# A change to a kernel

A Trainium2 kernel in raw Bass. Each change is traced through the code before it is run; then its result is given, and at the end why.

## The inputs

From the reference program:

~~~python
D_MODEL = 1024
BATCH = 1
SEQ = 256
DEPTH = 2
D_FF = ((8 * D_MODEL // 3 + 127) // 128) * 128
FFN_HALF = 0.5
N_SUB = 3
ML_HEADS = 4
ML_QK = D_MODEL // 2
ML_V = D_MODEL
ML_DK = ML_QK // ML_HEADS
ML_DV = ML_V // ML_HEADS
ML_CHUNK = 64
ML_IN = 2 * ML_QK + 2 * ML_V + 2 * ML_HEADS
MB_EXPAND = 2
MB_DI = MB_EXPAND * D_MODEL
MB_HEADDIM = 64
MB_HEADS = MB_DI // MB_HEADDIM
MB_GROUPS = 4
MB_HPG = MB_HEADS // MB_GROUPS
MB_STATE = 128
MB_CONV = 4
MB_CHUNK = 128
MB_CONV_DIM = MB_DI + 2 * MB_GROUPS * MB_STATE
MB_IN = 2 * MB_DI + 2 * MB_GROUPS * MB_STATE + MB_HEADS
N_MLSTM_LAYERS = (DEPTH + 1) // 2
N_MAMBA_LAYERS = DEPTH // 2
EPS = 1e-6
DEPTH_2 = 1
N_HEADS = 8
HEAD_DIM = 128
ATTN_WIDTH = N_HEADS * HEAD_DIM
CONV_WIDTH = 1024
CONV_K = 3
MOBA_BLOCK = 256
MOBA_TOPK = 3
Q_CHUNK = 8
N_BUCKETS = 32
MAX_DISTANCE = 128
IN_COLS = sum(IN_WIDTHS)
IN_OFFSETS = tuple(int(o) for o in np.cumsum(IN_WIDTHS)[:-1])
_drawn_inputs = setup_inputs
def setup_inputs(seed=0):
    out = dict(first_inputs(seed))
    for name, value in second_inputs(seed + 1).items():
        if name != "x":
            out[name + "_2"] = value
    return out
def setup_inputs(seed=0):
    import zlib
    import numpy as np
    out = dict(_drawn_inputs(seed))
    spreads = {}
    factors = {'mb_conv_b': 8.0, 'mb_D': 2.84, 'norm_g_2': 4.108, 'rel_bias_2': 14.412}
    for name, (base, spread) in spreads.items():
        noise = np.random.default_rng([zlib.crc32(name.encode()), seed]).standard_normal(out[name].shape)
        drawn = base * np.exp(spread * noise) if base else spread * noise
        out[name] = __import__('jax').numpy.asarray(drawn.astype(out[name].dtype))
    for name, factor in factors.items():
        out[name] = (out[name] * factor).astype(out[name].dtype)
    return out
~~~

## The kernel

This version passes the check below. Parts that the changes do not touch are left out, as marked.

~~~python
import numpy as np
from contextlib import ExitStack
import concourse.bass as bass
from concourse import mybir
F32 = mybir.dt.float32
F32R = mybir.dt.float32r
BF16 = mybir.dt.bfloat16
ALU = mybir.AluOpType
ACT = mybir.ActivationFunctionType
AX = mybir.AxisListType.X
P = 128
D = 1024
SEQ = 256
T = SEQ // P
KT = D // P
F = 2816
FB = 256
NF = F // FB
UNIT = 2048
SLOTS = 3
EPS = 1e-6
NEG = -1e30
H_ML, DK, DV = 4, 128, 256
# ... lines 24 to 27 left out
STAGES = 7
ROW_MOD = 0
ROW_C = ROW_MOD + 7 * 24
ROW_MBW = ROW_C + 16
# ... lines 32 to 38 stand in the diff
    def on(self, ins, k=1):
# ... lines 40 to 44 left out
    def enter(self, i, per):
        self.i, self.per, self.first = i, per, self.n
    def leave(self, steps):
        assert self.n - self.first == self.per, (self.n - self.first, self.per)
        self.n, self.i = self.first + self.per * steps, None
class Uses:
    def __init__(self, n):
        self.n, self.i, self.steps = [0] * n, None, 0
# ... lines 53 to 56 left out
    def enter(self, i, steps):
        self.i, self.steps = i, steps
    def leave(self):
        self.i = None
def build(nc, x_in, units, ada_units, rows, bcast, mlw, mlb, mbw, mbv, mbd, nw_ml, nw_mb, rel, onehot,
# ... lines 62 to 64 left out
    with ctx:
# ... lines 66 to 72 left out
        xhi = sb("xhi", [P, 16, SEQ], F32R)
        xlo = sb("xlo", [P, 16, SEQ], F32R)
        hf = sb("hf", [P, KT, SEQ])
        x = sb("x", [P, T, D])
        gp = sb("gp", [P, 2, D])
# ... lines 78 to 83 left out
        ones = sb("ones", [P, SEQ])
        zero = sb("zero", [1, 512], BF16)
        negh = sb("negh", [P, 8])
        ssx = sb("ssx", [P, 8, 8])
# ... lines 88 to 90 left out
        M = sb("M", [P, WORDS])
        ps = ctx.enter_context(nc.psum_tensor("ps", [P, 8, 512], F32))
        def m(off, *shape):
            n = int(np.prod(shape))
            assert off + n <= WORDS, off + n
            ap = M[:, off:off + n]
            return ap.rearrange("p (a b) -> p a b", b=shape[1]) if len(shape) == 2 else ap
        acc = m(0, 6144)
        araw = m(6144, 2, UNIT)
        brow = m(10240, 2, D)
        sil = m(12288, T, FB)
        g = m(12800, T, FB)
# ... lines 103 to 109 stand in the diff
        sm = m(13072, 8, 8)
# ... lines 111 to 127 left out
        hfl = hf[:, :, :].rearrange("p a b -> p (a b)")
# ... lines 129 to 141 left out
        oneh_sb = m(17024, REL)
# ... lines 143 to 148 stand in the diff
        w_hi = [sem(f"w_hi{s}") for s in range(SLOTS)]
        w_lo = [sem(f"w_lo{s}") for s in range(SLOTS)]
# ... lines 151 to 157 stand in the diff
            gt_ps gt_hi gt_lo
            ml_gate ml_na ml_e ml_u ml_l ml_rows ml_em ml_ct ml_cols ml_sc ml_nm ml_arg ml_E ml_ST ml_nd
# ... lines 160 to 164 left out
        S = {k: sem(k) for k in names}
        y_done = [sem(f"y_done{t}") for t in range(T)]
        x_new = [sem(f"x_new{t}") for t in range(T)]
        s1_ok = [sem(f"s1_ok{t}") for t in range(T)]
        sil_ok = [sem(f"sil_ok{t}") for t in range(T)]
        g_ok = [sem(f"g_ok{t}") for t in range(T)]
        pj_ok = [sem(f"pj_ok{b}") for b in range(2)]
        pj_free = [sem(f"pj_free{b}") for b in range(2)]
        KIND = ["ffn", "ml", "ffn", "ffn", "mb", "ffn", "hy"][:STAGES]
        FFN_NO = {0: 0, 2: 1, 3: 2, 5: 3}
# ... lines 175 to 177 left out
        ONE = 1
        LAST, used = {}, [0] * SLOTS
        for n_, kind_ in enumerate(KIND):
# ... lines 181 to 183 left out
            else:
                if kind_ == "hy":
                    used_before_hy = list(used)
                blocks, outs = {"ml": (6, 4), "mb": (10, 8), "hy": (20, 12)}[kind_]
# ... lines 188 to 193 left out
        def wait_y(eng, n, t):
            if t == 0:
# ... lines 196 to 211 stand in the diff
            us = Uses(SLOTS)
            aunit = [0]
            ua = Uses(2)
            def load(s, index):
                n = us.next(s)
                if us.i is not None or n > 0:
# ... lines 218 to 228 stand in the diff
                    sp.wait_ge(S["gp_ok"], k)
                sp.dma_start(brow[:, :, :], bass.AP(bcast.tensor, k * 2 * D, [[0, P], [1, 2 * D]]))\
                  .then_inc(S["brow_in"], 16)
# ... lines 232 to 236 left out
            sp.dma_start(negr_sb[0:H_AT, :], negrow[:, :]).then_inc(S["bias_in"], 16)
            sp.dma_start(rel_sb[0:32, :], rel[:, :]).then_inc(S["bias_in"], 16)
            for a in range(2, 8):
# ... lines 240 to 249 stand in the diff
            sp.dma_start(mlw_sb[:, :, :], mlw).then_inc(S["mlc_in"], 16)
            sp.dma_start(mlb_sb[0:4, :], mlb[0:4, :]).then_inc(S["mlc_in"], 16)
            sp.dma_start(mlb_sb[32:36, :], mlb[4:8, :]).then_inc(S["mlc_in"], 16)
            sp.dma_start(mbw_sb[:, :, :], mbw).then_inc(S["mbc_in"], 16)
            sp.dma_start(mbv_sb[:, :], mbv).then_inc(S["mbc_in"], 16)
            sp.dma_start(mbd_sb[:, :], bass.AP(mbd.tensor, 0, [[0, P], [1, H_MB]])).then_inc(S["mbc_in"], 16)
# ... lines 256 to 289 stand in the diff
                        sp.wait_ge(S["tr_ok"], 2 * n + 2)
                        sp.dma_start(nwm, bass.AP(nw_mb.tensor, 0, [[0, P], [1, DI]])).then_inc(S["nwm_in"], 16)
                    if kind == "hy":
                        for t in range(T):
                            sp.wait_ge(x_new[t], n)
                        sp.wait_ge(S["scratch_out"], 16)
                        sp.dma_start(bmr[:, :, 0:P], bass.AP(scratch.tensor, 0, [[1, P], [REL, H_AT], [1, P]]))\
# ... lines 297 to 311 stand in the diff
                        unit[0] += 2
                    else:
                        sp.dma_start(gp[:, 1, :], bass.AP(bcast.tensor, 13 * D, [[0, P], [1, D]])).then_inc(S["fg_in"], 16)
# ... lines 315 to 329 left out
        def _(pool):
# ... lines 331 to 345 left out
            def inv_rms(src, dst, count, ready):
# ... lines 347 to 350 left out
                pool.wait_ge(ready, taken[ready.name])
            for n, kind in enumerate(KIND):
# ... lines 353 to 362 stand in the diff
                    pool.tensor_tensor(og[:, 0, :], og[:, 0, :], nwl, ALU.mult).then_inc(S["ml_gw"], 1)
# ... lines 364 to 391 left out
        def _(act):
# ... lines 393 to 396 left out
            def hi(s):
                n = us.next(s)
                act.wait_ge(w_in[s], 16 * n + 16)
                if us.i is not None or n > 0:
                    act.wait_ge(w_used[s], n + CREDIT[s])
                act.activation(whi[:, s, :], raw[:, s, :], ACT.Copy).then_inc(w_hi[s], 1)
            def project(blocks, evacs, pb):
                with act.Fori(0, blocks) as i:
                    us.enter(i, blocks)
                    hi(0)
                    act.wait_ge(pj_ok[0], i + (pb + 1))
                    evacs(0, i)
                    n1 = i + us.n[1]
                    hi(1)
                    evacs(1, i)
                    us.leave()
# ... lines 413 to 422 left out
            def out_units(outs, more):
                for u in range(2, outs):
                    hi(u % SLOTS)
                if more:
                    hi(0)
# ... lines 428 to 435 stand in the diff
                        act.wait_ge(S["x_in"], 16)
                    else:
                        act.wait_ge(x_new[t], n)
                    act.activation(hfl[:, t * D:(t + 1) * D], x[:, t, :], ACT.Square,
                                   accum_out=ssx[:, n, t:t + 1]).then_inc(S["pre_ss"], 1)
                for half in range(2):
# ... lines 442 to 447 stand in the diff
                        if not (isinstance(done, int) and done == 0):
                            act.wait_ge(g_ok[t], done)
# ... lines 450 to 466 left out
                    act.wait_ge(w_used[2], us.n[2] + CREDIT[2])
                    act.wait_ge(S["gt_ps"], NF * f + NF)
# ... lines 469 to 475 stand in the diff
                    act.activation(gt[0:4, 5, :], gt[0:4, 4, :], ACT.Ln).then_inc(S["ml_l"], 1)
# ... lines 477 to 499 left out
# ... lines 500 to 506 stand in the diff
                    for q in range(2):
                        act.wait_ge(S["ml_tr"], q + 1)
                        act.activation(xhi[:, 4 * q:4 * q + 4, :], ps[:, 4 + 2 * q:6 + 2 * q, :], ACT.Copy)\
# ... lines 510 to 516 stand in the diff
# ... lines 517 to 576 left out
                if kind == "hy":
# ... lines 578 to 631 left out
                    for t in range(T):
                        act.wait_ge(S["hy_fx"], t + 1)
# ... lines 634 to 639 stand in the diff
                                       accum_out=ssx[:, n, 4 + t:5 + t]).then_inc(S["post_ss"], 1)
        @block.tensor
        def _(pe):
            us = Uses(SLOTS)
            pe.sem_inc(w_used[2], CREDIT[2])
            def mm(out, lhsT, rhs, start=False, stop=False):
                return pe.matmul(out, lhsT, rhs, start=start, stop=stop, skip_group_check=True)
# ... lines 647 to 650 left out
            def ready(s):
                pe.wait_ge(w_lo[s], us.next(s) + (1 + CREDIT[s]))
            def by_token(s, t, last):
                for kk in range(4):
                    k = 4 * s + kk
                    w = slice(kk * 512, kk * 512 + 512)
                    r = three(ps[:, 4 + t, :], xhi[:, k, t * P:(t + 1) * P], xlo[:, k, t * P:(t + 1) * P],
                              whi[:, s, w], wlo[:, s, w], start=(k == 0), stop=(k == 7))
                return r
# ... lines 660 to 711 left out
            def down(s, k, start=False, stop=False, done0=None):
                ready(s)
                for t in range(T):
                    for kk in range(2):
                        for n in range(2):
                            w = slice(kk * D + n * 512, kk * D + n * 512 + 512)
                            r = three(ps[:, 2 * t + n, :], xhi[:, k + kk, t * P:(t + 1) * P],
                                      xlo[:, k + kk, t * P:(t + 1) * P], whi[:, s, w], wlo[:, s, w],
                                      start=start and kk == 0, stop=stop and kk == 1)
# ... lines 721 to 738 stand in the diff
            pe.wait_ge(S["rows_in"], 16)
# ... lines 740 to 742 left out
# ... lines 743 to 749 stand in the diff
                for k in range(KT):
                    for t in range(T):
                        r = pe.transpose(ps[:, k // 2, (k % 2) * SEQ + t * P:(k % 2) * SEQ + (t + 1) * P],
# ... lines 753 to 760 stand in the diff
                            pe.wait_ge(S["hy_bm"], k - 1)
# ... lines 762 to 768 stand in the diff
                    b = NF * f
                    def turn(i):
                        for t in range(T):
                            pe.wait_ge(g_ok[t], i + (b + 1))
                        pe.wait_ge(S["gt_lo"], i + (b + ONE))
                        for kk in range(2):
                            for t in range(T):
                                r = pe.transpose(ps[:, 6, kk * SEQ + t * P:kk * SEQ + (t + 1) * P],
                                                 g[:, t, kk * P:(kk + 1) * P], ident[:, :])
                        r.then_inc(S["gt_ps"], 1)
# ... lines 779 to 782 left out
                    pe.wait_ge(S["pre_lo"], 2 * n + 2)
                    by_token(1, 0, True).then_inc(s1_ok[0], 1)
# ... lines 785 to 815 stand in the diff
                    pb = PROJ_BEFORE[n]
                    project(2, False, pb)
# ... lines 818 to 858 left out
                    for k in range(KT):
# ... lines 860 to 862 left out
                        if k % 4 == 3:
                            r.then_inc(S["ml_tr"], 1)
# ... lines 865 to 874 stand in the diff
                    pb = PROJ_BEFORE[n]
                    project(6, False, pb)
# ... lines 877 to 995 left out
        def _(dve):
            c = Count(S["acc_dve"])
            us = Uses(SLOTS)
            ua = Uses(2)
# ... lines 1000 to 1006 left out
            def lo(s):
                n = us.next(s)
# ... lines 1009 to 1022 stand in the diff
                        step(r)
                r.then_inc(a_used[s], 1)
# ... lines 1025 to 1030 stand in the diff
                        body(0, i)
                    lo(1)
                    if body:
# ... lines 1034 to 1039 stand in the diff
            def out_units(outs, more):
                for u in range(2, outs):
                    lo(u % SLOTS)
                if more:
                    lo(0)
                    lo(1)
            def mod_columns(k):
                r = ROW_MOD + 24 * k
                dve.wait_ge(S["mod_cols"], k + 1)
                mark(dve.tensor_tensor(shT[:, k, :], ps[:, 7, 0:8], cols[:, r:r + 8], ALU.add))
                step(dve.tensor_tensor(modc[:, :], ps[:, 7, 8:16], cols[:, r + 8:r + 16], ALU.add))
                dve.scalar_tensor_tensor(out=g1T[:, k, :], in0=modc[:, :], scalar=1.0, in1=cols[:, r + 16:r + 24],
# ... lines 1052 to 1064 stand in the diff
            def log1p(e, u, ln, z, u_ok, ln_ok):
                dve.tensor_scalar(u, e, 1.0, None, ALU.add).then_inc(u_ok, 1)
# ... lines 1067 to 1077 left out
            dve.wait_ge(S["wd_ps"], 1)
# ... lines 1079 to 1101 stand in the diff
                    for k in range(4 * half, 4 * half + 4):
                        r = dve.tensor_scalar(hf[:, k, :], ps[:, k // 2, (k % 2) * SEQ:(k % 2 + 1) * SEQ],
                                              g1T[:, n, k:k + 1], shT[:, n, k:k + 1], ALU.mult, ALU.add)
                    r.then_inc(S["pre_hf"], 1)
                for half in range(2):
                    dve.wait_ge(S["pre_hi"], 2 * n + half + 1)
# ... lines 1108 to 1162 stand in the diff
                    dve.wait_ge(S["mlc_in"], 64)
                    step(dve.tensor_scalar(G(1), ps[32:36, 7, 0:SEQ], mlb_sb[32:36, :], None, ALU.add))
# ... lines 1165 to 1171 left out
                    step(dve.tensor_tensor(G(8), G(0), G(7), ALU.subtract))
                    step(dve.tensor_tensor_scan(G(4), G(8), G(8), 0.0, ALU.max, ALU.max))
# ... lines 1174 to 1184 stand in the diff
                        e, q = E_ml[:, h, :], ps[:, h, 0:SEQ]
# ... lines 1186 to 1193 left out
                    for h in range(H_ML):
# ... lines 1195 to 1198 left out
                        if h:
# ... lines 1200 to 1205 stand in the diff
                                                  op0=ALU.mult, op1=ALU.max))
# ... lines 1207 to 1221 left out
                    for q in range(2):
                        dve.wait_ge(S["ml_hi"], q + 1)
# ... lines 1224 to 1230 stand in the diff
                    dve.wait_ge(S["mbc_in"], 48)
# ... lines 1232 to 1333 left out
                if kind == "hy":
# ... lines 1335 to 1420 left out
                    yb = vh
# ... lines 1422 to 1427 left out
                    for t in range(T):
                        dve.wait_ge(S["hy_fr"], t + 1)
# ... lines 1430 to 1442 stand in the diff
def _pairs(w):
# ... lines 1444 to 1450 left out
    for j, (kind, _, rest) in enumerate(stages):
# ... lines 1452 to 1471 left out
        ffn = [_ffn_units(a["ffn_w1"][layer, s], a["ffn_w3"][layer, s], a["ffn_w2"][layer, s]) for s in range(2)]
# ... lines 1473 to 1484 left out
    def ada(w, n):
        return w.reshape(4, 2, P, 3 * n, D).transpose(3, 0, 2, 1, 4).reshape(-1, P, UNIT)
    ada_units = np.concatenate([ada(a["ada_w"][0], 3), ada(a["ada_w"][1], 3), ada(a["w_ada_2"][0], 1)])
# ... lines 1488 to 1495 left out
    bcast = np.stack([adab[:, 2], post], 1).reshape(1, -1)
# ... lines 1497 to 1506 left out
        x_in=a["x"].reshape(SEQ, D), units=units, ada_units=ada_units, rows=rows, bcast=bcast, mlw=mlw,
# ... lines 1508 to 1512 left out
    args = [nc.dram_tensor(k, v.shape, mybir.dt.from_np(v.dtype), kind="ExternalInput").ap() for k, v in arrays.items()]
# ... lines 1514 to 1517 left out
~~~

## The check

Each version is built for the chip and then run in the instruction-level simulator with its race detector on. The run must end, and the outputs must be finite and agree with the reference within bounds. A version can fail by a data race, a semaphore race, a deadlock, NaN or inf, wrong values, a read of memory that it has not written, or a refusal by the build. The simulator fills memory that was never written with NaN and refuses most reads of bytes that still belong to an earlier tile.

## Change 1, to the kernel above

~~~diff
--- before.py
+++ after.py
@@ -32,7 +32,8 @@
 ROW_HYW = ROW_MBW + 5 * CONV_F
 ROWS = 384
 assert ROW_HYW + 24 <= ROWS
-ADA_GROUPS = {0: (1, 2), 2: (3,), 3: (4, 5), 5: (6,)}
+ADA_PLAN = {0: (8, 2, 4), 2: (36, 0, 2), 3: (48, 4, NF - 1), 5: (72, 0, 2)}
+ADA_ML = 24
 class Count:
     def __init__(self, sem):
         self.sem, self.n, self.i, self.per = sem, 0, None, 0
@@ -103,7 +104,11 @@
         qkT = m(0, 8, SEQ)
         vv = m(2048, T, D)
         og = m(4096, T, D)
-        am = m(6144, T, D)
+        am = m(0, T, D)
+        acc2 = m(6144, 3072)
+        araw2 = [m(16000, UNIT), hf[:, :, :].rearrange("p a b -> p (a b)")]
+        brow2 = m(4096, 2, D)
+        ml_junk = m(9216, 8, DV)
         E_ml = m(9216, H_ML, 384)
         gt = m(10752, 9, SEQ)
         colm = m(13056, T, 8)
@@ -143,6 +148,8 @@
         negr_sb = m(17408, REL)
         vrow = m(14712, 3, P)
         jrev = m(8192, P)
+        def yb_of(n):
+            return m(2048, T, D) if n == 1 else m(16000, T, D)
         def xn_of(n):
             return m(6144, T, D) if n == 6 else m(16000, T, D)
         w_in = [sem(f"w_in{s}") for s in range(SLOTS)]
@@ -151,7 +158,7 @@
         w_used = [sem(f"w_used{s}") for s in range(SLOTS)]
         a_in = [sem(f"a_in{s}") for s in range(2)]
         a_used = [sem(f"a_used{s}") for s in range(2)]
-        names = """x_in rows_in bias_in mlc_in mbc_in nwm_in scratch_in scratch_out bmr_in out_in brow_in
+        names = """x_in rows_in bias_in mlc_in mbc_in nwm_in scratch_in scratch_out bmr_in out_in brow_in brow2_in zero_acc2
             const zero_acc cols_tr cols_ok c_ok wd_ps wd_ok  acc_act acc_dve acc_pool
             post_ss post_rstd pre_ss pre_rstd xn_ok tr_ok pre_hf pre_hi pre_lo
             mod_cols mod_gate mods_ok gate_read gp_ok
@@ -196,16 +203,19 @@
                 eng.wait_ge(y_done[0], n + 1)
             else:
                 eng.wait_ge(w_used[LAST[n][0]], LAST[n][1])
-        MODS_BEFORE = {n_: 1 + sum(len(v) for k, v in ADA_GROUPS.items() if k < n_) for n_ in range(7)}
-        ADA_PEEL = {1: 2, 2: 4}
-        A_TOTAL = {}
-        at = [6, 6]
-        A_TOTAL[0] = tuple(at)
-        for n_ in (0, 2, 3, 5):
-            k = len(ADA_GROUPS[n_])
-            at = [at[0] + (12 if k == 2 else 11), at[1] + (12 if k == 2 else 1)]
-            for gr in ADA_GROUPS[n_]:
-                A_TOTAL[gr] = tuple(at)
+        GATES_BEFORE = [0, 2, 3, 4, 6, 6, 7]
+        def ada_steps(n):
+            two = ADA_PLAN[n][2]
+            return [(f_, k_, p_) for f_, k_, p_ in ((0, two, 2), (two, NF - 1 - two, 1)) if k_]
+        A_TOTAL = {"start": (4, 4)}
+        at = [4, 4]
+        for n_ in (0, 1, 2, 3, 5):
+            if n_ == 1:
+                at = [at[0] + 8, at[1] + 4]
+            else:
+                _, before_, two = ADA_PLAN[n_]
+                at = [at[0] + before_ // 2 + NF - 1, at[1] + before_ // 2 + two]
+            A_TOTAL[n_] = tuple(at)
         @block.sync
         def _(sp):
             unit = [0]
@@ -218,11 +228,11 @@
                     sp.wait_ge(w_lo[s], n + CREDIT[s])
                 sp.dma_start(raw[:, s, :], units[bass.ds(index, 1), :, :].rearrange("u p n -> p (u n)"))\
                   .then_inc(w_in[s], 16)
-            def load_ada(s, index):
+            def load_ada(s, index, place=(araw[:, 0, :], araw[:, 1, :])):
                 n = ua.next(s)
                 if ua.i is not None or n > 0:
                     sp.wait_ge(a_used[s], n)
-                sp.dma_start(araw[:, s, :], ada_units[bass.ds(index, 1), :, :].rearrange("u p n -> p (u n)"))\
+                sp.dma_start(place[s], ada_units[bass.ds(index, 1), :, :].rearrange("u p n -> p (u n)"))\
                   .then_inc(a_in[s], 16)
             def load_brow(k):
                 if k:
@@ -240,10 +250,9 @@
                 load_ada(a % 2, a)
             load(0, 0)
             load(1, 1)
-            for a in range(8, 12):
+            for a in range(8, 10):
                 load_ada(a % 2, a)
-            load_brow(0)
-            unit[0], aunit[0] = 2, 12
+            unit[0], aunit[0] = 2, 10
             sp.wait_ge(S["wd_ok"], 1)
             sp.wait_ge(S["cols_ok"], 1)
             sp.dma_start(nwl, bass.AP(nw_ml.tensor, 0, [[0, P], [1, D]])).then_inc(S["mlc_in"], 16)
@@ -256,34 +265,37 @@
             sp.dma_start(scratch[:, :], wdist[0:H_AT, :]).then_inc(S["scratch_out"], 16)
             for n, kind in enumerate(KIND):
                 if kind == "ffn":
-                    na = len(ADA_GROUPS[n])
-                    if n:
+                    if KIND[n - 1] != "ffn" and n:
                         for t in range(T):
                             sp.wait_ge(x_new[t], n)
-                    load_brow(MODS_BEFORE[n])
+                    if n == 2:
+                        sp.wait_ge(S["mod_gate"], 3)
                     load(0, unit[0])
                     load(1, unit[0] + 1)
-                    for a in range(ADA_PEEL[na]):
-                        load_ada(a % 2, aunit[0] + a)
+                    load_brow(GATES_BEFORE[n])
                     unit[0] += 2
-                    aunit[0] += ADA_PEEL[na]
-                    with sp.Fori(0, NF - 1) as i:
-                        us.enter(i, NF - 1)
-                        ua.enter(i, NF - 1)
-                        load(2, i * 3 + unit[0])
-                        load_ada(0, i * na + aunit[0])
-                        load(0, i * 3 + (unit[0] + 1))
-                        load(1, i * 3 + (unit[0] + 2))
-                        if na == 2:
-                            load_ada(1, i * na + (aunit[0] + 1))
-                        us.leave()
-                        ua.leave()
-                    unit[0] += 3 * (NF - 1)
-                    aunit[0] += na * (NF - 1)
+                    if n:
+                        for a in range(ADA_PLAN[n][1]):
+                            load_ada(a % 2, aunit[0])
+                            aunit[0] += 1
+                    for _, steps, per in ada_steps(n):
+                        with sp.Fori(0, steps) as i:
+                            us.enter(i, steps)
+                            ua.enter(i, steps)
+                            load(2, i * 3 + unit[0])
+                            load_ada(0, i * per + aunit[0])
+                            load(0, i * 3 + (unit[0] + 1))
+                            load(1, i * 3 + (unit[0] + 2))
+                            if per == 2:
+                                load_ada(1, i * per + (aunit[0] + 1))
+                            us.leave()
+                            ua.leave()
+                        unit[0] += 3 * steps
+                        aunit[0] += per * steps
                     load(2, unit[0])
                     unit[0] += 1
-                    if na == 2:
-                        load_brow(MODS_BEFORE[n] + 1)
+                    if n in (0, 3):
+                        load_brow(GATES_BEFORE[n] + 1)
                 else:
                     blocks, outs = {"ml": (6, 4), "mb": (10, 8), "hy": (20, 12)}[kind]
                     if kind == "mb":
@@ -297,15 +309,35 @@
                           .then_inc(S["bmr_in"], 16)
                         sp.dma_start(bmr[:, :, P:SEQ], bass.AP(scratch.tensor, P, [[1, P], [REL, H_AT], [1, P]]))\
                           .then_inc(S["bmr_in"], 16)
-                    with sp.Fori(0, blocks) as i:
-                        us.enter(i, blocks)
-                        load(0, i * 2 + unit[0])
-                        load(1, i * 2 + (unit[0] + 1))
-                        us.leave()
-                    unit[0] += 2 * blocks
+                    if kind == "ml":
+                        sp.wait_ge(S["tr_ok"], 2 * n + 2)
+                        sp.wait_ge(S["pre_lo"], 2 * n + 2)
+                        sp.wait_ge(S["ml_gate"], 1)
+                    for steps, per in ((4, 1), (2, 2)) if kind == "ml" else ((blocks, 0),):
+                        with sp.Fori(0, steps) as i:
+                            us.enter(i, steps)
+                            ua.enter(i, steps)
+                            load(0, i * 2 + unit[0])
+                            if per:
+                                load_ada(0, i * per + aunit[0], araw2)
+                            load(1, i * 2 + (unit[0] + 1))
+                            if per == 2:
+                                load_ada(1, i * per + (aunit[0] + 1), araw2)
+                            us.leave()
+                            ua.leave()
+                        unit[0] += 2 * steps
+                        aunit[0] += per * steps
                     for u in range(2, outs):
                         load(u % SLOTS, unit[0])
                         unit[0] += 1
+                        if kind == "ml":
+                            for s in range(2):
+                                load_ada(s, aunit[0], araw2)
+                                aunit[0] += 1
+                    if kind == "ml":
+                        sp.wait_ge(S["ml_tr"], 2)
+                        sp.dma_start(brow2[:, :, :], bass.AP(bcast.tensor, 2 * 2 * D, [[0, P], [1, 2 * D]]))\
+                          .then_inc(S["brow2_in"], 16)
                     if kind != "hy":
                         load(0, unit[0])
                         load(1, unit[0] + 1)
@@ -353,10 +385,15 @@
                 for t in range(T):
                     pool.wait_ge(S["pre_ss"], 2 * n + t + 1)
                     inv_rms(ssx[:, n, t:t + 1], ssx[:, n, 2 + t:3 + t], D, S["pre_rstd"])
-                if kind == "ffn":
-                    k = MODS_BEFORE[n]
-                    pool.wait_ge(S["mod_gate"], k)
-                    pool.memset(acc, 0.0).then_inc(S["zero_acc"], 1)
+                if n == 2:
+                    pool.wait_ge(S["gp_ok"], 3)
+                if n in (2, 3, 5):
+                    pool.wait_ge(S["mod_gate"], GATES_BEFORE[n])
+                    pool.memset({2: acc, 3: acc[:, 3 * D:6 * D], 5: acc[:, 0:3 * D]}[n], 0.0).then_inc(S["zero_acc"], 1)
+                if n == 1:
+                    for s in range(2):
+                        pool.wait_ge(a_used[s], A_TOTAL[0][s])
+                    pool.memset(acc2, 0.0).then_inc(S["zero_acc2"], 1)
                 if kind == "ml":
                     pool.wait_ge(S["mlc_in"], 64)
                     pool.wait_ge(S["ml_og"], 1)
@@ -428,8 +465,6 @@
                     hi(1)
             act.wait_ge(S["cols_ok"], 1)
             act.activation(cT[:, :], cols[:, ROW_C:ROW_C + 16], ACT.Silu).then_inc(S["c_ok"], 1)
-            hi(0)
-            hi(1)
             for n, kind in enumerate(KIND):
                 for t in range(T):
                     if n == 0:
@@ -442,6 +477,9 @@
                     act.wait_ge(S["pre_hf"], 2 * n + half + 1)
                     act.activation(xhi[:, 4 * half:4 * half + 4, :], hf[:, 4 * half:4 * half + 4, :], ACT.Copy)\
                        .then_inc(S["pre_hi"], 1)
+                if n == 0:
+                    hi(0)
+                    hi(1)
                 if kind == "ffn":
                     f = FFN_NO[n]
                     def silu(t, done):
@@ -469,7 +507,7 @@
                     act.activation(xhi[:, 8:10, :], ps[:, 6, :], ACT.Copy).then_inc(S["gt_hi"], 1)
                     hi(2)
                 if kind == "ml":
-                    act.wait_ge(S["gp_ok"], MODS_BEFORE[n])
+                    act.wait_ge(S["gp_ok"], GATES_BEFORE[n])
                     act.wait_ge(S["ml_na"], 1)
                     act.activation(gt[0:4, 3, :], gt[0:4, 2, :], ACT.Exp).then_inc(S["ml_e"], 1)
                     act.wait_ge(S["ml_u"], 1)
@@ -500,7 +538,7 @@
                     act.wait_ge(S["ml_r"], 1)
                     for t in range(T):
                         for h in range(H_ML):
-                            act.activation(hfl[:, (4 * t + h) * DV:(4 * t + h + 1) * DV],
+                            act.activation(ml_junk[:, 4 * t + h, :],
                                            ps[:, 2 * t + h // 2, (h % 2) * DV:(h % 2 + 1) * DV], ACT.Square,
                                            scale=sm[:, 2, 4 * t + h:4 * t + h + 1],
                                            accum_out=sm[:, 3, 4 * t + h:4 * t + h + 1]).then_inc(S["ml_ss"], 1)
@@ -510,7 +548,7 @@
                            .then_inc(S["ml_hi"], 1)
                     out_units(4, True)
                 if kind == "mb":
-                    act.wait_ge(S["gp_ok"], MODS_BEFORE[n])
+                    act.wait_ge(S["gp_ok"], GATES_BEFORE[n])
                     act.wait_ge(S["mb_na"], 1)
                     act.activation(dtt[0:H_MB, 2, :], dtt[0:H_MB, 1, :], ACT.Exp).then_inc(S["mb_e"], 1)
                     act.wait_ge(S["mbc_in"], 48)
@@ -634,6 +672,8 @@
                         act.activation(hfl[:, t * D:(t + 1) * D], x[:, t, :], ACT.Square,
                                        accum_out=ssx[:, n, 4 + t:5 + t]).then_inc(S["hy_fs"], 1)
                 else:
+                    if n == 1:
+                        act.wait_ge(a_used[1], A_TOTAL[1][1])
                     for t in range(T):
                         wait_y(act, n, t)
                         act.activation(hfl[:, t * D:(t + 1) * D], ps[:, 2 * t:2 * t + 2, :], ACT.Square,
@@ -721,18 +761,23 @@
                     if t == 0 and done0 is not None:
                         r.then_inc(done0, 1)
                 r.then_inc(w_used[s], 1)
-            def modulation(k, a):
+            def mod_sums(k):
+                return acc2 if k == 2 else acc[:, 3 * D * (k % 2):3 * D * (k % 2) + 3 * D]
+            def shift_scale(k, when):
                 for s in range(2):
-                    pe.wait_ge(a_used[s], A_TOTAL[k][s])
+                    pe.wait_ge(a_used[s], A_TOTAL[when][s])
                 if k:
                     pe.wait_ge(S["mods_ok"], k)
                 for q in range(16):
-                    r = mm(ps[:, 7, q:q + 1], acc[:, a + q * P:a + (q + 1) * P], ones[:, 0:1], start=True, stop=True)
+                    r = mm(ps[:, 7, q:q + 1], mod_sums(k)[:, q * P:(q + 1) * P], ones[:, 0:1], start=True, stop=True)
                 r.then_inc(S["mod_cols"], 1)
+            def gate(k, when):
+                for s in range(2):
+                    pe.wait_ge(a_used[s], A_TOTAL[when][s])
                 if k:
                     pe.wait_ge(S["gate_read"], k)
                 for q in range(2):
-                    r = mm(ps[:, 4 + q, :], ones[:, 0:P], acc[:, a + 2 * D + q * 512:a + 2 * D + (q + 1) * 512],
+                    r = mm(ps[:, 4 + q, :], ones[:, 0:P], mod_sums(k)[:, 2 * D + q * 512:2 * D + (q + 1) * 512],
                            start=True, stop=True)
                 r.then_inc(S["mod_gate"], 1)
             pe.wait_ge(S["const"], 5)
@@ -743,7 +788,6 @@
             pe.wait_ge(S["bias_in"], 48)
             mm(ps[0:H_AT, 5, 0:REL], rel_sb[0:32, :], oneh_sb[0:32, :], start=True, stop=True).then_inc(S["wd_ps"], 1)
             pe.wait_ge(S["wd_ok"], 1)
-            modulation(0, 0)
             for n, kind in enumerate(KIND):
                 pe.wait_ge(S["xn_ok"], 2 * n + 2)
                 xn = xn_of(n)
@@ -753,8 +797,10 @@
                                          xn[:, t, k * P:(k + 1) * P], ident[:, :])
                     if k % 4 == 3:
                         r.then_inc(S["tr_ok"], 1)
+                if n == 0:
+                    shift_scale(0, "start")
                 if kind == "hy":
-                    pe.wait_ge(S["gate_read"], MODS_BEFORE[n])
+                    pe.wait_ge(S["gate_read"], GATES_BEFORE[n])
                     pe.wait_ge(S["hy_gs"], 1)
                     for k in range(4):
                         if k >= 2:
@@ -762,7 +808,8 @@
                         mm(ps[:, 4 + k % 2, :], jrev, bmr[:, 2 * k:2 * k + 2, :], start=True, stop=True)\
                             .then_inc(S["hy_flip"], 1)
                     pe.wait_ge(S["hy_bm"], 4)
-                pe.wait_ge(S["gate_read"], MODS_BEFORE[n])
+                if n:
+                    pe.wait_ge(S["gate_read"], GATES_BEFORE[n])
                 pe.wait_ge(S["pre_lo"], 2 * n + 1)
                 if kind == "ffn":
                     f = FFN_NO[n]
@@ -785,31 +832,40 @@
                     by_token(1, 1, True).then_inc(w_used[1], 1)
                     for q in range(4):
                         mm(ps[:, q, :], zero[0:1, 0:P], zero[0:1, :], start=True)
-                    with pe.Fori(0, NF - 1) as i:
-                        us.enter(i, NF - 1)
-                        ready(0)
-                        for t in range(T):
-                            pe.wait_ge(g_ok[t], i + (b + 1))
-                            r = by_token(0, t, False)
-                        r.then_inc(w_used[0], 1)
-                        turn(i)
-                        ready(1)
-                        by_token(1, 0, True).then_inc(s1_ok[0], 1)
-                        by_token(1, 1, True).then_inc(w_used[1], 1)
-                        pe.wait_ge(S["gt_lo"], i + (b + 1 + ONE))
-                        down(2, 8)
-                        us.leave()
+                    for first, steps, _ in ada_steps(n):
+                        with pe.Fori(0, steps) as i:
+                            us.enter(i, steps)
+                            ready(0)
+                            for t in range(T):
+                                pe.wait_ge(g_ok[t], i + (b + first + 1))
+                                r = by_token(0, t, False)
+                            r.then_inc(w_used[0], 1)
+                            turn(i + first)
+                            ready(1)
+                            by_token(1, 0, True).then_inc(s1_ok[0], 1)
+                            by_token(1, 1, True).then_inc(w_used[1], 1)
+                            pe.wait_ge(S["gt_lo"], i + (b + first + 1 + ONE))
+                            down(2, 8)
+                            us.leave()
                     turn(NF - 1)
-                    for q, k in enumerate(ADA_GROUPS[n][:1]):
-                        modulation(k, 0)
+                    if n == 0:
+                        gate(0, 0)
+                        shift_scale(1, 0)
+                    else:
+                        k = {2: 3, 3: 4, 5: 6}[n]
+                        shift_scale(k, n)
+                        gate(k, n)
                     pe.wait_ge(S["gt_lo"], b + NF + ONE)
                     down(2, 8, stop=True, done0=y_done[0])
-                    for k in ADA_GROUPS[n][1:]:
-                        modulation(k, 3 * D)
+                    if n == 0:
+                        gate(1, 0)
+                    if n == 3:
+                        shift_scale(5, n)
+                        gate(5, n)
                 if kind == "ml":
                     pe.wait_ge(S["mlc_in"], 64)
                     pe.wait_ge(S["pre_lo"], 2 * n + 2)
-                    pe.wait_ge(S["mods_ok"], MODS_BEFORE[n])
+                    pe.wait_ge(S["mods_ok"], GATES_BEFORE[n])
                     for k in range(KT):
                         r = mm(ps[0:36, 7, 0:SEQ], mlw_sb[:, k, :], hf[:, k, :], start=(k == 0), stop=(k == 7))
                     r.then_inc(S["ml_gate"], 1)
@@ -865,10 +921,12 @@
                     for u in range(4):
                         pe.wait_ge(S["ml_lo"], u // 2 + 1)
                         down(u % SLOTS, 2 * u, start=(u == 0), stop=(u == 3), done0=y_done[0] if u == 3 else None)
+                    shift_scale(2, 1)
+                    gate(2, 1)
                 if kind == "mb":
                     pe.wait_ge(S["mbc_in"], 48)
                     pe.wait_ge(S["pre_lo"], 2 * n + 2)
-                    pe.wait_ge(S["mods_ok"], MODS_BEFORE[n])
+                    pe.wait_ge(S["mods_ok"], GATES_BEFORE[n])
                     for k in range(KT):
                         r = mm(ps[0:H_MB, 7, 0:SEQ], mbw_sb[:, k, :], hf[:, k, :], start=(k == 0), stop=(k == 7))
                     r.then_inc(S["mb_gate"], 1)
@@ -1009,14 +1067,14 @@
                 dve.wait_ge(w_hi[s], n + 1)
                 dve.tensor_tensor(wlo[:, s, :], raw[:, s, :], whi[:, s, :].bitcast(F32), ALU.subtract)\
                    .then_inc(w_lo[s], 1)
-            def ada(s, a, k0, after):
+            def ada(s, a, k0, after, total=acc, place=(araw[:, 0, :], araw[:, 1, :])):
                 n = ua.next(s)
                 dve.wait_ge(a_in[s], 16 * n + 16)
                 if after is not None:
                     dve.wait_ge(a_used[after[0]], after[1])
-                sums = acc[:, bass.ds((a // 4) * D, D)]
+                sums = total[:, bass.ds((a // 4) * D, D)]
                 for kk in range(2):
-                    r = dve.scalar_tensor_tensor(out=sums, in0=araw[:, s, kk * D:(kk + 1) * D],
+                    r = dve.scalar_tensor_tensor(out=sums, in0=place[s][:, kk * D:(kk + 1) * D],
                                                  scalar=cT[:, bass.ds((a % 4) * 2 + (k0 + kk), 1)], in1=sums,
                                                  op0=ALU.mult, op1=ALU.add)
                     if kk == 0:
@@ -1025,6 +1083,7 @@
             def project(blocks, body=None, per=0):
                 with dve.Fori(0, blocks) as i:
                     us.enter(i, blocks)
+                    ua.enter(i, blocks)
                     c.enter(i, per)
                     lo(0)
                     if body:
@@ -1034,6 +1093,7 @@
                         body(1, i)
                     c.leave(blocks)
                     us.leave()
+                    ua.leave()
             def after_piece(p):
                 if p % 4 in (1, 3):
                     lo((0, 1)[p % 4 == 3])
@@ -1052,13 +1112,17 @@
                                          op0=ALU.add, op1=ALU.mult).then_inc(S["mods_ok"], 1)
             def mod_gate(k):
                 dve.wait_ge(S["mod_gate"], k + 1)
-                dve.wait_ge(S["brow_in"], 16 * k + 16)
-                dve.tensor_tensor(gp[:, k % 2, :], ps[:, 4:6, :].rearrange("p a b -> p (a b)"), brow[:, 0, :], ALU.add)\
+                bw = brow2 if k == 2 else brow
+                if k == 2:
+                    dve.wait_ge(S["brow2_in"], 16)
+                else:
+                    dve.wait_ge(S["brow_in"], 16 * (k + 1 - (k > 2)))
+                dve.tensor_tensor(gp[:, k % 2, :], ps[:, 4:6, :].rearrange("p a b -> p (a b)"), bw[:, 0, :], ALU.add)\
                    .then_inc(S["gate_read"], 1)
                 dve.wait_ge(S["gate_read"], k + 1)
                 if k < 6:
                     dve.scalar_tensor_tensor(out=gp[:, k % 2, :], in0=gp[:, k % 2, :],
-                                             scalar=1.0 if k in (1, 4) else 0.5, in1=brow[:, 1, :],
+                                             scalar=1.0 if k in (1, 4) else 0.5, in1=bw[:, 1, :],
                                              op0=ALU.mult, op1=ALU.mult).then_inc(S["gp_ok"], 1)
                 else:
                     dve.tensor_copy(gp[:, k % 2, 0:1], gp[:, k % 2, 0:1]).then_inc(S["gp_ok"], 1)
@@ -1079,23 +1143,29 @@
             dve.tensor_tensor(wdist[0:H_AT, :], ps[0:H_AT, 5, 0:REL], negr_sb[0:H_AT, :], ALU.add).then_inc(S["wd_ok"], 1)
             dve.wait_ge(S["c_ok"], 1)
             dve.wait_ge(S["zero_acc"], 1)
-            last = None
-            for a in range(12):
-                ada(a % 2, a, 0, last)
-                last = (a % 2, ua.n[a % 2])
-                if a == 7:
-                    lo(0)
-                    lo(1)
-            mod_columns(0)
-            mod_gate(0)
-            for n, kind in enumerate(KIND):
-                xn = xn_of(n)
+            last = [None]
+            def ada_one(s, *args, **kw):
+                ada(s, *args[:2], last[0], *args[2:], **kw)
+                last[0] = (s, ua.n[s])
+            def normed_x(n):
                 if n == 0:
                     dve.wait_ge(S["x_in"], 16)
                 for t in range(T):
                     dve.wait_ge(S["pre_rstd"], 2 * n + t + 1)
-                    dve.tensor_scalar(xn[:, t, :], x[:, t, :], ssx[:, n, 2 + t:3 + t], None, ALU.mult)\
+                    dve.tensor_scalar(xn_of(n)[:, t, :], x[:, t, :], ssx[:, n, 2 + t:3 + t], None, ALU.mult)\
                        .then_inc(S["xn_ok"], 1)
+            ada_one(0, 0, 0)
+            normed_x(0)
+            for a in range(1, 8):
+                ada_one(a % 2, a, 0)
+            mod_columns(0)
+            for n, kind in enumerate(KIND):
+                if n == 3:
+                    ada_one(0, 0, 0)
+                if n:
+                    normed_x(n)
+                if n == 3:
+                    ada_one(1, 1, 0)
                 dve.wait_ge(S["mods_ok"], n + 1)
                 for half in range(2):
                     dve.wait_ge(S["tr_ok"], 2 * n + half + 1)
@@ -1108,55 +1178,67 @@
                     s_ = slice(4 * half, 4 * half + 4)
                     dve.tensor_tensor(xlo[:, s_, :], hf[:, s_, :], xhi[:, s_, :].bitcast(F32), ALU.subtract)\
                        .then_inc(S["pre_lo"], 1)
-                if n in (1, 4):
-                    mod_columns(n + 1)
-                    mod_gate(n + 1)
+                if n == 0:
+                    lo(0)
+                    lo(1)
+                if n == 1:
+                    mod_gate(1)
+                if n == 4:
+                    mod_columns(5)
+                    mod_gate(5)
                 if kind == "ffn":
                     f = FFN_NO[n]
                     b = NF * f
-                    na = len(ADA_GROUPS[n])
-                    k0 = 8 if ADA_GROUPS[n] == (6,) else 0
+                    k0 = 8 if n == 5 else 0
+                    a_next = {0: 8, 2: 12, 3: 2, 5: 0}[n]
                     def gate_up(t, i):
                         dve.wait_ge(sil_ok[t], i + 1)
                         if t == 0 and not (isinstance(i, int) and i == 0):
                             dve.wait_ge(S["gt_ps"], i)
                         dve.tensor_tensor(g[:, t, :], sil[:, t, :], ps[:, 4 + t, FB:2 * FB], ALU.mult)\
                            .then_inc(g_ok[t], 1)
+                    if ADA_PLAN[n][1]:
+                        for a in range(2):
+                            ada_one(a, a_next, k0)
+                            a_next += 1
                     lo(0)
                     gate_up(0, b)
                     lo(1)
                     gate_up(1, b)
-                    dve.wait_ge(S["zero_acc"], f + 2)
-                    last = None
-                    for a in range(ADA_PEEL[na]):
-                        ada(a % 2, a, k0, last)
-                        last = (a % 2, ua.n[a % 2])
-                    dve.wait_ge(a_used[last[0]], last[1])
-                    with dve.Fori(0, NF - 1) as i:
-                        us.enter(i, NF - 1)
-                        ua.enter(i, NF - 1)
-                        c.enter(i, na)
-                        lo(2)
-                        before = (1, i + ua.n[1]) if na == 2 else (0, i + ua.n[0])
-                        ada(0, i * na + ADA_PEEL[na], k0, before)
-                        dve.wait_ge(S["gt_hi"], i + (b + 1))
-                        dve.tensor_tensor(xlo[:, 8:10, :], ps[:, 6, :].rearrange("p (a b) -> p a b", b=SEQ),
-                                          xhi[:, 8:10, :].bitcast(F32), ALU.subtract).then_inc(S["gt_lo"], 1)
-                        lo(0)
-                        gate_up(0, i + (b + 1))
-                        gate_up(1, i + (b + 1))
-                        lo(1)
-                        if na == 2:
-                            ada(1, i * na + (ADA_PEEL[na] + 1), k0, (0, i + (ua.n[0] - (NF - 1) + 1)))
-                        c.leave(NF - 1)
-                        ua.leave()
-                        us.leave()
+                    if n:
+                        dve.wait_ge(S["zero_acc"], FFN_NO[n] + 1)
+                    for first, steps, per in ada_steps(n):
+                        dve.wait_ge(a_used[last[0][0]], last[0][1])
+                        with dve.Fori(0, steps) as i:
+                            us.enter(i, steps)
+                            ua.enter(i, steps)
+                            c.enter(i, per)
+                            lo(2)
+                            ada(0, i * per + a_next, k0, (per - 1, i + ua.n[per - 1]))
+                            dve.wait_ge(S["gt_hi"], i + (b + first + 1))
+                            dve.tensor_tensor(xlo[:, 8:10, :], ps[:, 6, :].rearrange("p (a b) -> p a b", b=SEQ),
+                                              xhi[:, 8:10, :].bitcast(F32), ALU.subtract).then_inc(S["gt_lo"], 1)
+                            lo(0)
+                            gate_up(0, i + (b + first + 1))
+                            gate_up(1, i + (b + first + 1))
+                            lo(1)
+                            if per == 2:
+                                ada(1, i * per + (a_next + 1), k0, (0, i + (ua.n[0] - steps + 1)))
+                            c.leave(steps)
+                            ua.leave()
+                            us.leave()
+                        a_next += per * steps
+                        last[0] = (per - 1, ua.n[per - 1])
                     dve.wait_ge(S["gt_hi"], b + NF)
                     dve.tensor_tensor(xlo[:, 8:10, :], ps[:, 6, :].rearrange("p (a b) -> p a b", b=SEQ),
                                       xhi[:, 8:10, :].bitcast(F32), ALU.subtract).then_inc(S["gt_lo"], 1)
                     lo(2)
-                    mod_columns(ADA_GROUPS[n][0])
-                    mod_gate(ADA_GROUPS[n][0])
+                    if n == 0:
+                        mod_gate(0)
+                        mod_columns(1)
+                    else:
+                        mod_columns({2: 3, 3: 4, 5: 6}[n])
+                        mod_gate({2: 3, 3: 4, 5: 6}[n])
                 if kind == "ml":
                     G = lambda j: gt[0:4, j, :]
                     dve.wait_ge(S["ml_gate"], 1)
@@ -1174,11 +1256,19 @@
                     dve.tensor_tensor(G(2), G(4), G(7), ALU.add).then_inc(S["ml_rows"], 1)
                     dve.wait_ge(S["ml_em"], 1)
                     dve.tensor_scalar(G(2), G(4), -1.0, None, ALU.mult).then_inc(S["ml_rows"], 1)
-                    project(2)
+                    def ada_ml(b, i):
+                        if b == 0:
+                            ada(0, i + ml_a[0], 0, (0, i + ua.n[0]), acc2, araw2)
+                    ml_a = [0]
+                    dve.wait_ge(S["zero_acc2"], 1)
+                    dve.wait_ge(a_used[last[0][0]], last[0][1])
+                    project(2, ada_ml, 1)
+                    ml_a[0] = 2
                     dve.wait_ge(S["ml_ct"], 1)
                     dve.tensor_copy(colm[:, :, :], ps[:, 7, 256:272].rearrange("p (a b) -> p a b", b=8))\
                        .then_inc(S["ml_cols"], 1)
-                    project(2)
+                    project(2, ada_ml, 1)
+                    last[0] = (0, ua.n[0])
                     dve.wait_ge(S["ml_cols"], 1)
                     def exponent(h):
                         dve.wait_ge(S["ml_nm"], h + 1)
@@ -1200,6 +1290,7 @@
                             after_piece(2 * h - 1)
                         dve.wait_ge(S["ml_nd"], h + 1)
                         dve.tensor_copy(sm[:, 0, h:8:4], ps[:, 6 + h % 2, 384:386]).then_inc(S["ml_den"], 1)
+                        ada_one(h % 2, 4 + h, 0, total=acc2, place=araw2)
                     after_piece(7)
                     dve.wait_ge(S["ml_den"], H_ML)
                     step(dve.scalar_tensor_tensor(out=sm[:, 1, :], in0=sm[:, 0, :], scalar=-1.0, in1=sm[:, 0, :],
@@ -1224,7 +1315,9 @@
                         dve.tensor_tensor(xlo[:, 4 * q:4 * q + 4, :], ps[:, 4 + 2 * q:6 + 2 * q, :].rearrange(
                             "p a (c b) -> p (a c) b", b=SEQ), xhi[:, 4 * q:4 * q + 4, :].bitcast(F32), ALU.subtract)\
                            .then_inc(S["ml_lo"], 1)
-                    out_units(4, True)
+                    for u in (2, 3, 4, 5):
+                        lo((2, 0, 0, 1)[u - 2])
+                        ada_one(u % 2, 6 + u, 0, total=acc2, place=araw2)
                 if kind == "mb":
                     R = lambda j: dtt[0:H_MB, j, :]
                     dve.wait_ge(S["mb_gate"], 1)
@@ -1430,13 +1523,16 @@
                         dve.scalar_tensor_tensor(out=yb[:, t, :], in0=x[:, t, :], scalar=ssx[:, n, 6 + t:7 + t],
                                                  in1=gp[:, 1, :], op0=ALU.mult, op1=ALU.mult).then_inc(S["hy_out"], 1)
                 else:
-                    yb = m(16000, T, D)
+                    yb = yb_of(n)
                     for t in range(T):
                         dve.wait_ge(S["post_rstd"], 2 * n + t + 1)
                         step(dve.scalar_tensor_tensor(out=yb[:, t, :], in0=ps[:, 2 * t:2 * t + 2, :]
                                                       .rearrange("p a b -> p (a b)"), scalar=ssx[:, n, 6 + t:7 + t],
                                                       in1=gp[:, n % 2, :], op0=ALU.mult, op1=ALU.mult))
                         dve.tensor_tensor(x[:, t, :], x[:, t, :], yb[:, t, :], ALU.add).then_inc(x_new[t], 1)
+                    if n == 1:
+                        mod_columns(2)
+                        mod_gate(2)
 def _halves(w):
     k, n = w.shape
     return w.reshape(2, 4, P, n // 512, 512).transpose(3, 0, 2, 1, 4).reshape(-1, P, UNIT)
~~~

### Trace

1. The hunks in order.
- ADA_PLAN replaces ADA_GROUPS.
- Layout: `am` moves to words 0-2047. New are `acc2` 6144-9215, `araw2` (16000-18047 and `hf`), `brow2` 4096-6143 and `ml_junk` 9216-11263. `yb_of(1)` is 2048-4095.
- Semaphores: `brow2_in` and `zero_acc2` are added, A_TOTAL is computed anew, and GATES_BEFORE is new.
- Sync: fewer opening loads, split FFN loops, modulation loads in the mLSTM stage, `brow2`.
- Pool: partial memsets.
- Scalar: `hi(0)`, `hi(1)` come later at n=0, the junk target changes, and there is a wait on `a_used[1]`.
- Tensor: `modulation` becomes `shift_scale` (bank 7) and `gate` (banks 4, 5), in new places.
- Vector: `normed_x`, `ada_one`, split loops, mLSTM sums, `brow2`, `yb_of`.

2. Do the modulation units add up? Each group has 12 units, 84 in all.
- Opening: 0-7, slots (4,4).
- n=0: units 8, 9, then 4 trips of 2 and 6 of 1, ending at 23. Slots add 1+10 and 1+4, giving (15,9).
- n=1: sync loads 4x1 + 2x2 + 4 = 12, units 24-35, slots (8,4). Vector takes 0-3 on slot 0, 4-7 on 0,1,0,1 and 8-11 on 0,1,0,1. Slot order matches.
- n=2: 2x2 + 8 = 12, slots (10,2).
- n=3: 4 + 20 = 24, slots (12,12).
- n=5: 12, slots (10,2).

A_TOTAL gives the same numbers.

3. Does each sum land where tensor reads it? At n=0, a=8..11 goes to acc[2D:3D] and a=12..23 to acc[3D:6D], so groups 0 and 1 match `k % 2`. At n=2, `a_next` 12 puts group 3 in the upper half. At n=3, a=0..11 is group 4 below and 12..23 is group 5 above. At n=5, group 6 is below with k0=8. Group 2 has `acc2`. Every placement agrees.

4. Is each half zero first? The opening memset makes `zero_acc` 1. n=2 clears all (2), n=3 the upper half (3), n=5 the lower half (4), and vector waits FFN_NO+1 = 2, 3, 4. The n=3 peel writes acc[0:D] before its `zero_acc` wait. That half was cleared at n=2, and n=2 summed only into the upper half, so the peel starts from zero. Pool's n=3 memset touches only 3D:6D and waits for `mod_gate` 4, after group 3 was read.

5. Does the opening deadlock? Vector now runs `ada_one(0, 0, 0)`, then `normed_x(0)`, which needs `x_in`. Sync stalls at unit 3 until unit 1 is used. If the x load stood after that loop, both would stop. Every sync line from the loop to the first stage is printed and none loads x, so it is issued earlier. Tensor's `shift_scale(0, "start")` follows transposes that need `xn_ok` 2, already issued, and needs (4,4), which vector reaches before `mod_columns(0)`. Scalar's late `hi` calls precede vector's `lo(0)`, `lo(1)`, which follow `pre_lo`. The new xn write at 16000 covers `oneh_sb` and `negr_sb`: vector waited `wd_ps` for tensor's read, and its own negr read is earlier than the instruction that the `step` in `ada_one(0, 0, 0)` waits for.

6. FFN loops. For n=0, first trip: sync loads unit 10 on slot 0 after `a_used[0]` 5, which unit 8 supplies before vector's loop. Vector's wait is `(per - 1, i + ua.n[per - 1])`, slot 1 at 5 for i=0, the count after unit 9. Trip 3 waits for 8. The second loop starts with `last[0]` = (1, 9), then slot 0 at 9+i, ending at 15. The index `i + (b + first + 1)` runs 1..4, then 5..10, so the gt and g counts are continuous. The step count per trip is 2, then 1, equal to the `c.enter` argument. At n=3 the four peeled units alternate slots, the third waiting for the first.

7. Gate order. Tensor raises `mod_gate` as 0, 1 (n=0), 2 (n=1), 3 (n=2), 4, 5 (n=3), 6 (n=5). Vector consumes 0 at n=0, 1 in n=1, 2 at its end, 3, 4, then 5 in n=4, and 6. The `brow` loads are 0, 1, 3, 4, 5, 6, giving 16, 32, 48, 64, 80, 96, and `16 * (k + 1 - (k > 2))` gives these. `load_brow(k)` waits `gp_ok` k. `gp[:, k % 2]` is overwritten only after stage k-2's vector use. Banks 4 and 5 are free: `turn(NF - 1)` waited both `g_ok`, and later gates wait `gate_read` k. Bank 7 waits `mods_ok` k. At n=1 tensor waits `gate_read` 2 before projecting; vector supplies it after the transposes already issued.

8. mLSTM loads and the queue. Could `lo` and modulation loads block each other in the head phase?
- Sync issues slot-0 weight A, unit 4, slot-1 weight A, unit 5, slot-0 weight B, unit 6, slot-1 weight B, unit 7.
- Vector runs unit 4 (h=0), `lo(0)`, unit 5 (h=1), `lo(1)`, unit 6 (h=2), `lo(0)`, unit 7 (h=3), `lo(1)`. Weight B on slot 0 needs `lo(0)` of h=1, before unit 6; weight B on slot 1 needs `lo(1)` of h=2, before unit 7.
- Output phase: load 2, units 8, 9, load 0, units 10, 11, against `lo(2)`, 8, `lo(0)`, 9, `lo(0)`, 10, `lo(1)`, 11. Unit 10 waits for 8, unit 11 for 9, and the second `lo(0)` comes after both waits.

No cycle.

9. `araw2`. Slot 0 covers xn of n=1 and slot 1 covers `hf`. Sync waits `tr_ok` 4 (xn read), `pre_lo` 4 (`hf` read by scalar and vector) and `ml_gate` 1 (`hf` read by tensor). Scalar's squares now go to `ml_junk`, and the final squares into `hfl` wait `a_used[1]` at its n=1 total, raised by the last read. Slot 0 is next written as xn of n=2 by vector, after its own sums. Some mLSTM lines are left out and could hold another user; none printed does.

10. `acc2` covers old `araw`. Pool waits both A_TOTAL[0] counts before its memset and vector waits `zero_acc2`. At n=2 sync refills `araw` only after `mod_gate` 3, raised by the gate matmul that ends the reads of `acc2`; the Trainium skill's TensorE page says matmuls complete in program order, so `shift_scale(2, 1)` is done too.

11. Other overlays. `am` covers `qkT`, whose reads precede the head sums vector waited for through `ml_nd`. `ml_junk` covers `E_ml` and gt rows 0, 1; scalar writes it after `ml_r`, behind `ml_den` 4. `brow2` covers `og`; `ml_tr` 2 means `am` is complete and transposed. Pool's n=2 memset waits `gp_ok` 3, past the `brow2` read, and `pre_ss` of n=2, past `yb`. `yb_of(1)` covers `vv`, read before the y products.

12. End of n=1 on tensor: banks 4-7 held the transposes, and `ml_lo` 2 was waited at u=2, so `shift_scale(2, 1)` and `gate(2, 1)` overwrite read data. `gate_read` 2 and `mods_ok` 2 are met. The needed `a_used` totals come from vector work that waits only on scalar, on sync, on Pool and on tensor work issued before these two calls. PSUM reads go only to scalar and vector, which the Trainium skill's PSUM page allows.

13. Weighing: counts, gates, zeroing and order all close. The riskiest new access is the DMA of modulation units into `hf` during the mLSTM stage, closed by `sp.wait_ge(S["ml_gate"], 1)` before it and `act.wait_ge(a_used[1], A_TOTAL[1][1])` after it. What remains is an unseen user of `hf` or words 16000-18047. The forecast is a pass.

Verdict before the run: it passes the check (chance of passing: 86 in 100).

### Result

The version passed the check.

## Why change 1 passed

A near version failed with a data race:

~~~text
RaceCondition: Single-core race (core 0)
READ(M) without proper synchronization with prior op WRITE(M) which is Pool instruction #38, but this READ is only synchronized with Pool instructions through #33.
Prior Instruction I-808 :  PL Memset wait:S[mod_gate]>=3 out=[dt.float32@M_set:[[18432, 128], [1, 6144]]] mode=Const constant=0  update:S[zero_acc]++1
Current Instruction I-6515 : DVE TensorTensor wait:S[brow2_in]>=16 out=[dt.float32@gp_set:[[2048, 128], [1, 1024]]] in=[dt.float32@ps_set+2048:[[4096, 128], [1, 1024]], dt.float32@M_set+4096:[[18432, 128], [1, 1024]]] op=AluOpType.add  update:S[gate_read]++1
  Fi
~~~

From that version to this one:

~~~diff
--- before.py
+++ after.py
@@ -386,4 +386,6 @@
                     pool.wait_ge(S["pre_ss"], 2 * n + t + 1)
                     inv_rms(ssx[:, n, t:t + 1], ssx[:, n, 2 + t:3 + t], D, S["pre_rstd"])
+                if n == 2:
+                    pool.wait_ge(S["gp_ok"], 3)
                 if n in (2, 3, 5):
                     pool.wait_ge(S["mod_gate"], GATES_BEFORE[n])
~~~

The rule is in the code. Words read on one engine may be overwritten by another only once the read is ordered before the overwrite, here by a semaphore that the reader raises when it has read them. `brow2 = m(4096, 2, D)` fills words 4096 to 6143, inside `acc`, words 0 to 6143, and Pool clears all of `acc` at n=2.

The near version ordered that memset only by `pre_ss` and `mod_gate` 3. The tensor engine raises `mod_gate` 3 in `gate(2, 1)`, and that same value releases vector's `mod_gate(2)`, so it says nothing of the reads of `bw`. `pre_ss` does not help either: it follows `x_new`, which vector raises before `mod_columns(2)` and `mod_gate(2)`.

The message names this pair. I-808 is the Pool memset of 6144 words, waiting `mod_gate` 3. I-6515 is the vector add reading 1024 words from `M_set+4096`, which is `bw[:, 0, :]`.

The added lines are `if n == 2:` and `pool.wait_ge(S["gp_ok"], 3)`. `gp_ok` reaches 3 with the `scalar_tensor_tensor` of k=2, which reads `bw[:, 1, :]` and first waits `gate_read` 3, so both rows have been read. Nothing on that path waits for the memset: vector's `zero_acc` 2 wait comes later.

On a chip. No chip run of this version is shown, and a pass in the simulator leaves that open.

The trace in hindsight. The forecast was right. Step 11 decided it: it ties Pool's n=2 memset to `gp_ok` 3, "past the `brow2` read", the order whose absence the near version's message reports. Step 13 ranked the loads into `hf` as riskiest instead; that is also a real overlay, closed by the lines it quotes.

The recounts agree: 84 units, slot totals (15,9) after n=0, additions of (8,4) at n=1, six `brow` loads ending at 96.

Steps 5, 9 and 11 leaned in part on left-out lines: the load of x, other users of `hf` and of words 16000 to 18047, and the readers of `qkT`, `og`, `E_ml` and `vv`. The pass settles these doubts for the simulator.

To carry over. When a buffer is laid inside a region that another engine later clears, check that the clear is ordered after the last read of that buffer, as the wait for `gp_ok` 3 orders it here. A semaphore that merely releases the reader, as `mod_gate` 3 does here, does not order the clear after the read.
